# A change to a kernel

A Trainium2 kernel in raw Bass. Each change is traced through the code before it is run; then its result is given, and at the end why.

## The inputs

From the reference program:

~~~python
D_MODEL = 2048
BATCH = 1
SEQ = 256
DEPTH = 1
DEC_BATCH = 8
DEC_SEQ = 1
PAST_LEN = 256
PAGE_SIZE = 128
MIX_WIDTH = D_MODEL
ATT_WIDTH = MIX_WIDTH // 2
CONV_WIDTH = MIX_WIDTH - ATT_WIDTH
V_DIM = 128
N_ATT_HEADS = ATT_WIDTH // V_DIM
QK_HALF = V_DIM // 2
QK_DIM = 2 * QK_HALF
CONV_K = 3
N_GROUPS = 4
EXPERTS_PER_GROUP = 8
N_EXPERTS = N_GROUPS * EXPERTS_PER_GROUP
TOP_K = 2
D_EXPERT = D_MODEL // 4
MOE_BLOCK = 128
Q_BLOCK = 128
EPS = 1e-6
IN_COLS = 3 * ATT_WIDTH + 3 * CONV_WIDTH
kernel_name = "hybrid_diffattn_shortconv_hiermoe_step"
_drawn_inputs = setup_inputs
def setup_inputs(seed: int = 0) -> dict:
    key = jax.random.key(seed)
    ks = jax.random.split(key, 26)
    f32 = jnp.float32
    def nrm(k, shape, scale):
        return jax.random.normal(k, shape, f32) * scale
    n_pages = PAST_LEN // PAGE_SIZE
    n_used = DEC_BATCH * n_pages
    n_pool = n_used + max(1, n_used // 4)
    page_table = jax.random.permutation(ks[5], n_pool)[:n_used].reshape(DEC_BATCH, n_pages).astype(jnp.int32)
    return {
        "x_prompt": nrm(ks[0], (BATCH, SEQ, D_MODEL), 1.0),
        "x_sample": nrm(ks[1], (DEC_BATCH, DEC_SEQ, D_MODEL), 1.0),
        "cache_k": nrm(ks[2], (DEPTH, n_pool, PAGE_SIZE, N_ATT_HEADS, QK_DIM), 1.0),
        "cache_v": nrm(ks[3], (DEPTH, n_pool, PAGE_SIZE, N_ATT_HEADS, V_DIM), 1.0),
        "state_conv": nrm(ks[4], (DEPTH, DEC_BATCH, CONV_K - 1, CONV_WIDTH), 1.0),
        "page_table": page_table,
        "norm_mix": 1.0 + nrm(ks[6], (DEPTH, D_MODEL), 0.02),
        "w_in": nrm(ks[7], (DEPTH, D_MODEL, IN_COLS), D_MODEL ** -0.5),
        "g_q": 1.0 + nrm(ks[8], (DEPTH, QK_HALF), 0.02),
        "g_k": 1.0 + nrm(ks[9], (DEPTH, QK_HALF), 0.02),
        "lam_q1": nrm(ks[10], (DEPTH, QK_HALF), 0.1),
        "lam_k1": nrm(ks[11], (DEPTH, QK_HALF), 0.1),
        "lam_q2": nrm(ks[12], (DEPTH, QK_HALF), 0.1),
        "lam_k2": nrm(ks[13], (DEPTH, QK_HALF), 0.1),
        "g_sub": 1.0 + nrm(ks[14], (DEPTH, V_DIM), 0.02),
        "conv_w": nrm(ks[15], (DEPTH, CONV_K, CONV_WIDTH), CONV_K ** -0.5),
        "w_out": nrm(ks[16], (DEPTH, MIX_WIDTH, D_MODEL), MIX_WIDTH ** -0.5),
        "norm_ffn": 1.0 + nrm(ks[17], (DEPTH, D_MODEL), 0.02),
        "w_router_group": nrm(ks[18], (DEPTH, D_MODEL, N_GROUPS), D_MODEL ** -0.5),
        "b_router_group": nrm(ks[19], (DEPTH, N_GROUPS), 0.01),
        "w_router_expert": nrm(ks[20], (DEPTH, D_MODEL, N_EXPERTS), D_MODEL ** -0.5),
        "b_router_expert": nrm(ks[21], (DEPTH, N_EXPERTS), 0.01),
        "w_gate": nrm(ks[22], (DEPTH, N_EXPERTS, D_MODEL, D_EXPERT), D_MODEL ** -0.5),
        "w_up": nrm(ks[23], (DEPTH, N_EXPERTS, D_MODEL, D_EXPERT), D_MODEL ** -0.5),
        "w_down": nrm(ks[24], (DEPTH, N_EXPERTS, D_EXPERT, D_MODEL), D_EXPERT ** -0.5),
    }
def setup_inputs(seed=0):
    import zlib
    import numpy as np
    out = dict(_drawn_inputs(seed))
    spreads = {}
    factors = {'g_q': 3.228,
     'lam_q1': 5.193,
     'g_sub': 8.403,
     'b_router_group': 4.504,
     'b_router_expert': 26.83,
     'norm_ffn': 4.018}
    for name, (base, spread) in spreads.items():
        noise = np.random.default_rng([zlib.crc32(name.encode()), seed]).standard_normal(out[name].shape)
        drawn = base * np.exp(spread * noise) if base else spread * noise
        out[name] = __import__('jax').numpy.asarray(drawn.astype(out[name].dtype))
    for name, factor in factors.items():
        out[name] = (out[name] * factor).astype(out[name].dtype)
    return out
~~~

## The kernel

This version passes the check below. Parts that the changes do not touch are left out, as marked.

~~~python
from contextlib import ExitStack
import concourse.bass as bass
from concourse import mybir
F32 = mybir.dt.float32
I32 = mybir.dt.int32
ALU = mybir.AluOpType
ACT = mybir.ActivationFunctionType
AX = mybir.AxisListType
P = 128
D = 2048
KT = D // P
SEQ = 256
NB = 8
T = SEQ + NB
TT = 3
H = 8
HD = 128
HALF = HD // 2
ATT = H * HD
CONV = D - ATT
# ... lines 21 to 27 left out
F = D // 4
FC = F // P
# ... lines 30 to 32 left out
SLOTS = 8
UNIT = 4096
UC = UNIT // KT
TPU = UC // P
EG = 4
C = P // EG
NG = NE // EG
PASS_SLOTS = NE * C
MAXPASS = -(-T // C)
UPE = 6
UPG = UPE * EG
RG = 8
RE = RG + NE
FRONT = ([("q", u) for u in range(4)] + [("k", u) for u in range(4)] + [("v", u) for u in range(4)]
         + [("C", 0), ("X", 0), ("B", 0), ("QB", 0), ("KP", 0), ("KP", 1),
            ("C", 1), ("X", 1), ("B", 1), ("QB", 1), ("KP", 2),
            ("C", 2), ("X", 2), ("B", 2), ("KP", 3),
            ("C", 3), ("X", 3), ("B", 3)]
         + [("VP", u) for u in range(4)] + [("W", u) for u in range(8)])
NFRONT = len(FRONT)
COLUMN = {"q": 0, "k": ATT, "v": 2 * ATT, "B": 3 * ATT, "C": 3 * ATT + CONV, "X": 3 * ATT + 2 * CONV}
# ... lines 54 to 63 left out
PPU = 4
CONSTS = [("ident", P), ("ones", P), ("fold", C), ("blk", P), ("sel", H * NB), ("dist", SEQ), ("kpos", PAST),
          ("slope", 1), ("neg_c1", 1), ("c0", 1), ("valid", TT), ("kth", MAXPASS), ("eps", 1)]
CONST_AT, _n = {}, 0
for _name, _w in CONSTS:
    CONST_AT[_name] = (_n, _n + _w)
    _n += _w
NCONST = _n
LATE = [("iota", P), ("tri", P), ("base", NE), ("pad", 512 - 2 * P - NE)]
LATE_AT, _n = {}, 0
for _name, _w in LATE:
    LATE_AT[_name] = (_n, _n + _w)
    _n += _w
# ... lines 77 to 83 stand in the diff
        self.eng, self.sem, self.n, self.base = eng, sem, 0, 0
    def add(self, ins):
        ins.then_inc(self.sem, 1)
        self.n += 1
    def wait(self):
        self.eng.wait_ge(self.sem, self.base + self.n)
    def do(self, ins):
        self.add(ins)
        self.wait()
def build(nc, ins, outs):
    ctx = ExitStack()
    with ctx:
        def sb(name, shape, dt=F32):
            return ctx.enter_context(nc.sbuf_tensor(name, shape, dt))
        def sem(name):
            return ctx.enter_context(nc.semaphore(name))
        ring = sb("ring", [P, SLOTS, UNIT])
        xa = sb("xa", [P, TT, D])
        bc = sb("bc", [P, 2 * KT * T])
# ... lines 103 to 110 left out
        bank = [ctx.enter_context(nc.psum_tensor(f"bank{i}", [P, 512], F32)) for i in range(8)]
# ... lines 112 to 120 left out
        ident = const("ident")
        hT = bc[:, 0:KT * T].rearrange("p (k t) -> p k t", t=T)
        qkT = bc[:, KT * T:].rearrange("p (k t) -> p k t", t=T)
        vrow = xa[:, 0, :].rearrange("p (t c) -> p t c", t=2)
        qrows = xa[0:NB, 0, 0:ATT]
        tmp = xa[:, 1:3, :].rearrange("p a n -> p (a n)")
# ... lines 127 to 142 left out
        pvrows = xa[:, 0, 0:ATT]
# ... lines 144 to 169 left out
        rawrows = ring[:, SLOTS - 1, 0:256]
        lamraw = ring[:, SLOTS - 1, 256:256 + 4 * HALF]
        lamprod = ring[:, SLOTS - 1, 512:512 + HALF]
        sqjunk = ring[:, SLOTS - 2, 0:D]
        spread = ring[:, SLOTS - 2, D:D + TT * P].rearrange("p (t c) -> p t c", t=TT)
        rstdB = ring[:, SLOTS - 3, D:D + T]
        sqjunk2 = ring[:, SLOTS - 3, 0:D]
        xT = bc[:, 0:2 * KT * P].rearrange("p (t k c) -> p t k c", t=2, k=KT)
        yT = [bc[:, 6144 + T * i:6144 + T * i + T] for i in range(2)]
        junk_act = [bc[:, 7808 + P * t:7808 + P * (t + 1)] for t in range(TT)]
        wrv = bc[:, 6672:6672 + KT * RE].rearrange("p (k e) -> p k e", k=KT)
        logitsT = bc[0:RE, 7312:7312 + T]
        outrows = bc[:, 7576:7704]
        rbias = bc[:, 7704:7704 + RE]
        h2 = bc[:, 0:TT * D].rearrange("p (t d) -> p t d", t=TT)
        sel = bc[:, 6144:6528].rearrange("p (t s) -> p t s", t=TT)
        gate = bc[:, 6528:6912].rearrange("p (t s) -> p t s", t=TT)
        second = [late("tri"), late("pad")[:, 0:P], const("blk")]
# ... lines 188 to 193 stand in the diff
        ye = catf[:, D:2 * D]
        o[0] = 0
        def rt(n):
            o[0] += n
            return catf[:, D + o[0] - n:D + o[0]].rearrange("p (t e) -> p t e", t=TT)
        logits = rt(TT * RE)
        gs, w_n, ew = (rt(TT) for _ in range(3))
        goh, gex, geneg = (rt(TT * GROUPS) for _ in range(3))
        lem, oh1, oh2, work, slotmap = (rt(TT * NE) for _ in range(5))
        gtop, etop, gat, eat = (rt(TT * 8) for _ in range(4))
        ranki = rt(TT * NE).rearrange("p t e -> p (t e)").bitcast(I32)
        bothf = catf[:, D + o[0]:D + o[0] + 4 * NE]
        both = bothf[:, 0:TT * NE].rearrange("p (t e) -> p t e", t=TT)
        o[0] += 4 * NE
        gidx = catf[:, D + o[0]:D + o[0] + TT * 8].bitcast(mybir.dt.uint32).rearrange("p (t e) -> p t e", t=TT)
        o[0] += TT * 8
        eidx = catf[:, D + o[0]:D + o[0] + TT * 8].bitcast(mybir.dt.uint32).rearrange("p (t e) -> p t e", t=TT)
        o[0] += TT * 8
        cmax = catf[:, D + o[0]:D + o[0] + 1]
        cpass = catf[:, D + o[0] + 1:D + o[0] + 2]
        cwork = catf[:, D + o[0] + 2:D + o[0] + 2 + MAXPASS]
        assert D + o[0] + 2 + MAXPASS <= KT * T
        pos1, pos2, w1, w2 = (route[:, TT * i:TT * i + TT] for i in range(4))
        slot_full = [sem(f"slot_full{i}") for i in range(SLOTS)]
# ... lines 218 to 282 left out
        y_added = sem("y_added")
# ... lines 284 to 286 left out
        h2_ready = sem("h2_ready")
        wr_ready = sem("wr_ready")
        logits_copied = sem("logits_copied")
        logits_T = sem("logits_T")
        ssq_sum = sem("ssq_sum")
        s_pv_copied = sem("s_pv_copied")
        s_picked = sem("s_picked")
        s_whole = sem("s_whole")
        router = sem("router")
        gex_ready = sem("gex_ready")
        gexed = sem("gexed")
        assigned = sem("assigned")
        ranked = sem("ranked")
        routed = sem("routed")
# ... lines 301 to 306 stand in the diff
        g_done = sem("g_done")
        u_done = sem("u_done")
        g_copied = sem("g_copied")
        u_copied = sem("u_copied")
        folded = sem("folded")
        silu_done = sem("silu_done")
        act_ready = sem("act_ready")
        unit_used = sem("unit_used")
        down_done = sem("down_done")
        ye_act = sem("ye_act")
        ye_dve = sem("ye_dve")
        mixed = sem("mixed")
        mix_added = sem("mix_added")
# ... lines 320 to 331 left out
        def arrived(eng, unit):
            s, value = front_at[unit]
            eng.wait_ge(slot_full[s], value)
# ... lines 335 to 346 left out
        def _(sp):
            w_in = ins["w_in"].rearrange("l (k p) n -> (l p) k n", p=P)
            w_out = ins["w_out"].rearrange("l (k p) n -> (l p) k n", p=P)
            xp = ins["x_prompt"].rearrange("o (t p) d -> (o t) p d", p=P)
            for t in range(2):
                sp.dma_start(xa[:, t, :], xp[t]).then_inc(x_in[t], 16)
            sp.dma_start(pages[:, :], ins["page_table"].rearrange("(o b) g -> o (b g)", o=1)).then_inc(pages_in, 16)
            n_vecs = [0]
            def vec(dst, src):
                sp.dma_start(dst, src).then_inc(vecs_in, 16)
                n_vecs[0] += 1
            vec(rawrows[3 * CT + KT:3 * CT + 2 * KT, 0:P], ins["norm_mix"].rearrange("l (k p) -> (l k) p", p=P))
            vec(gffn, ins["norm_ffn"].rearrange("l (p k) -> (l p) k", k=KT))
            for c in range(2):
                vec(gqk[c * HALF:(c + 1) * HALF, 0:1], ins["g_q"].rearrange("l (d o) -> (l d) o", o=1))
                vec(gqk[c * HALF:(c + 1) * HALF, 1:2], ins["g_k"].rearrange("l (d o) -> (l d) o", o=1))
            vec(gsub[:, 0:1], ins["g_sub"].rearrange("l (d o) -> (l d) o", o=1))
            for i, name in enumerate(("lam_q1", "lam_k1", "lam_q2", "lam_k2")):
                vec(lamraw[:, i * HALF:(i + 1) * HALF], ins[name].partition_broadcast(P).rearrange("p l d -> p (l d)"))
            vec(rawrows[3 * CT:3 * CT + KT, 0:P], ins["norm_ffn"].rearrange("l (k p) -> (l k) p", p=P))
            vec(rawrows[0:3 * CT, 0:P], ins["conv_w"].rearrange("l j (i p) -> (l j i) p", p=P))
            vec(rawrows[:, P:2 * P], ins["state_conv"].rearrange("l b j (i p) -> (l b j i) p", p=P))
            assert n_vecs[0] == VECS
            sp.wait_ge(vecs_in, VECS * 16)
            sp.wait_ge(consts_in, 16)
            for n, (kind, u) in enumerate(FRONT):
                s = slot_of(n)
                if n == SLOTS - 3:
                    sp.wait_ge(h_ready, KT)
                    sp.wait_ge(act_step, 1)
                if n >= SLOTS:
                    used_wait(sp, n - SLOTS)
                if kind == "W":
                    sp.dma_start(ring[:, s, :].rearrange("p (k c) -> p k c", k=KT),
                                 w_out[:, :, u * UC:(u + 1) * UC]).then_inc(slot_full[s], 16)
                elif kind == "QB":
                    sp.wait_ge(q_stored, 16)
                    sp.dma_start(ring[:, s, :].rearrange("p (b c) -> p b c", b=4),
                                 qrows_dram[4 * u:4 * u + 4, :].partition_broadcast(P)).then_inc(slot_full[s], 16)
                elif kind in ("KP", "VP"):
                    if (kind, u) == ("KP", 0):
                        sp.wait_ge(pages_in, 16)
                    pool_rows = ins["cache_k" if kind == "KP" else "cache_v"].rearrange("l n s h c -> (l n) s (h c)")
                    for i in range(PPU):
                        j = u * PPU + i
                        page = sp.value_load(pages[0:1, j:j + 1], min_val=0, max_val=pool_rows.shape[0] - 1)
                        sp.dma_start(ring[:, s, i * ATT:(i + 1) * ATT],
                                     pool_rows[bass.ds(page, 1), :, :].rearrange("o s c -> s (o c)")
                                     ).then_inc(slot_full[s], 16)
                else:
                    c0 = COLUMN[kind] + u * UC
                    sp.dma_start(ring[:, s, :].rearrange("p (k c) -> p k c", k=KT),
# ... lines 399 to 413 stand in the diff
                    sp.wait_ge(unit_used, it * (3 * EG) + (3 * j + i // 2 + 1))
                else:
                    sp.wait_ge((g_done, u_done, down_done)[i // 2], it * EG + (j + 1))
            def group(g, it):
                for j in range(EG):
                    for i in range(UPE):
                        m = j * UPE + i
                        s = slot_of(NFRONT + m)
                        expert_used(m - SLOTS, it)
                        stream_unit(g, j, i, s)
            for m in range(UPG):
                s = slot_of(NFRONT + m)
                j, i = divmod(m, UPE)
                if m < SLOTS:
                    used_wait(sp, NFRONT + m - SLOTS)
# ... lines 429 to 431 left out
            with sp.Fori(1, NG) as g:
                group(g, g)
            sp.wait_ge(routed, 1)
            npass = sp.value_load(npass_sb[0:1, 0:1], min_val=1, max_val=MAXPASS)
            with sp.If(npass > 1):
                with sp.Fori(1, npass) as r:
                    with sp.Fori(0, NG) as g:
                        group(g, r * NG + g)
            with sp.Else():
                pass
            y = outs["y_prompt"].rearrange("o (t p) d -> (o t) p d", p=P)
            every = npass * (NG * MIXES)
            for t, a, b in ((0, 0, 1024), (1, 0, 1024), (2, 0, D), (0, 1024, 2048), (1, 1024, 1536), (1, 1536, 2048)):
                sp.wait_ge(mix_added, every + (MIX_ORDER.index((t, b // 512 - 1 if t < 2 else None)) + 1))
                if t < 2:
                    sp.dma_start(y[t][:, a:b], xa[:, t, a:b]).then_inc(y_stored, 16)
                else:
                    for n in range(4):
                        sp.dma_start(outs["y_sample"].rearrange("b o d -> b (o d)")[:, n * 512:(n + 1) * 512],
                                     xa[n * C:n * C + NB, 2, 0:512]).then_inc(y_stored, 16)
            sp.wait_ge(y_stored, 144)
            sp.wait_ge(state_stored, 16)
            sp.wait_ge(stored[0], STORED[0] + 16)
            sp.wait_ge(stored[1], STORED[1] + 16 * NB)
        @block.tensor
        def _(pe):
# ... lines 458 to 460 left out
            for k in range(KT):
                if k >= len(XBANKS):
                    pe.wait_ge(xT_copied, k - len(XBANKS) + 1)
                for t in range(TT):
                    m = pe.transpose(x_bank(k)[:, P * t:P * t + P], xa[:, t, k * P:(k + 1) * P], ident)
                m.then_inc(h_T, 1)
                if k == len(XBANKS) - 1:
                    pe.wait_ge(vecs_in, VECS * 16)
                    nr = 3 * CT + 2 * KT
                    pe.transpose(bank[7][:, 0:nr], rawrows[0:nr, 0:P], ident[0:nr, 0:nr])
                    pe.transpose(bank[7][:, P:2 * P], rawrows[:, P:2 * P], ident).then_inc(raw_T, 1)
# ... lines 472 to 476 left out
            def bank_free(n):
# ... lines 478 to 484 left out
                s, value = {"q": (qk_ready, i + 1), "k": (qk_ready, H + i + 1), "v": (v_copied, i + 1),
                            "C": (c_copied, i + 1), "X": (u_ready, i + 1), "B": (conv_ready, i + 1),
                            "W": (y_copied, i + 1)}[kind]
                pe.wait_ge(s, value)
            def tile(n):
# ... lines 490 to 493 left out
                w = ring[:, front_at[unit][0], :].rearrange("p (k c) -> p k c", k=KT)
                order = range(KT)
                src = hT
                if kind == "W":
                    order = [*range(H, KT), *range(H)]
                    src = cat
                for n_k, k in enumerate(order):
# ... lines 501 to 506 left out
                    m = pe.matmul(bank[n % 3][:, 0:T], w[:, k, (i % TPU) * P:(i % TPU + 1) * P], src[:, k, :],
# ... lines 508 to 514 left out
            def rows(t):
                src = qkT[:, t, :] if t < 2 * H else vT[t % 2]
# ... lines 517 to 522 left out
                if t >= H:
                    for i in range(2):
                        pe.transpose(bank[4][:, i * P:i * P + P], src[:, i * P:i * P + P], ident)
                pe.transpose(bank[4][0:NB, 2 * P:3 * P], src[:, SEQ:T], ident).then_inc(rows_T, 1)
# ... lines 527 to 542 left out
            def head_turn(h):
# ... lines 544 to 546 left out
                pe.transpose(bank[7][:, 0:P], diff[:, 2 * P:3 * P], ident)
                pe.transpose(bank[7][:, P:2 * P], diff[:, 0:P], ident)
                pe.transpose(bank[7][:, 2 * P:3 * P], diff[:, P:2 * P], ident).then_inc(diff_T, 1)
# ... lines 550 to 555 left out
            def sample_rows():
                pe.wait_ge(page_sum, NPAGES)
                pe.wait_ge(biased, H)
                for g in range(NPG):
                    pe.transpose(bank[5][:, g * PAGE:(g + 1) * PAGE],
                                 keysc[:, g, :, :, :].rearrange("p c h b -> p (c h b)"), ident)
                pe.wait_ge(self_ready, 1)
                pe.matmul(bank[6][:, 0:1], selfqk, const("ones")[:, 0:1], start=True, stop=True).then_inc(s_T, 1)
            def sample_keys():
                pe.wait_ge(s_probs, 1)
                for g in range(NPG):
                    pe.matmul(bank[6][:, g * H * NB:(g + 1) * H * NB], rowsc[:, g * PAGE:(g + 1) * PAGE], const("sel"),
                              start=True, stop=True)
                pe.matmul(bank[6][:, 2 * H * NB:3 * H * NB], const("ones"), selfsel, start=True, stop=True).then_inc(s_pair, 1)
            def sample_pv():
                pe.wait_ge(s_pair_copied, 2)
                pe.wait_ge(rows_out, 3 * H)
                for b in range(NB):
# ... lines 574 to 576 left out
                    for g in range(NPG):
                        page = ((b % 2) * NPG + g) * ATT
                        for half in range(2):
                            m = pe.matmul(bank[4 + half][C * (b % 4):C * (b % 4 + 1), :], pairw[:, g, b, :],
                                          ring[:, front_at[("VP", u)][0], page + half * 512:page + (half + 1) * 512],
                                          start=b < 4 and g == 0, stop=b >= 4 and g == NPG - 1, skip_group_check=True)
                    if b % 2:
                        m.then_inc(s_pv, 1)
            def sample_pick():
                pe.wait_ge(s_pv_copied, 2)
                pe.wait_ge(o_rooted, H)
                pick = ident.rearrange("p (j r h) -> p h r j", j=4, h=H)
# ... lines 589 to 617 left out
            pe.transpose(bank[5][0:(2 + NB) * CT, 0:P], stash, ident).then_inc(stash_T, 1)
            def y_turn(j):
# ... lines 620 to 627 left out
                for t in range(2):
                    pe.transpose(b[:, t * P:(t + 1) * P], yT[j % 2][:, t * P:(t + 1) * P], ident)
                pe.transpose(b[0:NB, 2 * P:3 * P], yT[j % 2][:, SEQ:T], ident)
# ... lines 631 to 641 left out
            for t in range(TT):
                n = P if t < 2 else NB
                m = pe.transpose(bank[5][0:n, t * RE:(t + 1) * RE], logitsT[:, t * P:t * P + n], ident[0:RE, 0:RE])
# ... lines 645 to 654 left out
            with pe.Fori(0, npass) as r:
                with pe.Fori(0, NG) as g:
                    it = r * NG + g
                    def weights(j, i):
                        m = j * UPE + i
                        s = slot_of(NFRONT + m)
                        before = sum(slot_of(NFRONT + x) == s for x in range(m + 1))
                        pe.wait_ge(slot_full[s], it * (16 * UPG // SLOTS) + (front_total[s] + 16 * before))
                        return ring[:, s, :]
                    def unit_products(j, b, i):
                        w = weights(j, 2 * b + i).rearrange("p (k f) -> p k f", f=F)
                        for k in range(8):
                            c = k % 4
# ... lines 668 to 687 stand in the diff
                    for t in range(TT):
                        m = pe.transpose(bank[3][:, t * P:(t + 1) * P], gate[:, t, :], ident)
                    m.then_inc(gate_T, 1)
                    pe.wait_ge(gateT_copied, it + 1)
                    def mix(x):
                        t, n = MIX_ORDER[x]
                        if x >= 3:
                            pe.wait_ge(mix_added, it * MIXES + (x - 3 + 1 + MIXES))
                        to = bank[5 + x % 3]
                        if t < 2:
                            m = pe.matmul(to[:, :], gateT[:, t, :], ye[:, n * 512:(n + 1) * 512], start=True, stop=True)
                        else:
                            for n in range(4):
                                m = pe.matmul(to[n * C:(n + 1) * C, :], gateT[:, 2, 0:C], ye[:, n * 512:(n + 1) * 512],
                                              start=True, stop=True, skip_group_check=True)
                        m.then_inc(mixed, 1)
                    for j in range(EG):
                        e = it * EG + j
                        def fold(x, src, copied):
                            pe.wait_ge(copied, e + 1)
                            for c in range(FC):
                                m = pe.matmul(bank[3][:, (x * FC + c) * C:(x * FC + c + 1) * C], src[:, c::FC], const("fold"),
                                              start=True, stop=True)
                            return m
                        if j >= 1:
                            unit_products(j, 0, 0)
                            unit_products(j, 0, 1)
                        unit_products(j, 1, 0)
                        fold(0, g_sb, g_copied)
# ... lines 717 to 737 stand in the diff
            act.dma_start(consts[:, :], ins["consts"]).then_inc(consts_in, 16)
            act.wait_ge(x_in[0], 16)
            A(sqjunk, xa[:, 0, :], ACT.Square, accum_out=ssum[:, 0:1]).then_inc(sums1, 1)
            act.wait_ge(x_in[2], 16)
            act.wait_ge(sums1, 1)
            A(sqjunk, xa[:, 2, :], ACT.Square, accum_out=ssum[:, 2:3]).then_inc(sums1, 1)
            act.wait_ge(consts_in, 16)
            act.wait_ge(sums1, 2)
            act.wait_ge(sums1_dve, 1)
            A(srstd[:, 0:TT], ssum[:, 0:TT], ACT.Sqrt, bias=const("eps"), scale=1.0 / D).then_inc(sqrt1, 1)
            for k in range(KT):
                act.wait_ge(h_T, k + 1)
                A(cat[:, k, :], x_bank(k)[:, 0:T], ACT.Copy).then_inc(xT_copied, 1)
                if k == len(XBANKS) - 1:
                    act.wait_ge(raw_T, 1)
                    A(rawT, bank[7][:, 0:3 * CT + 2 * KT], ACT.Copy)
                    A(prevT, bank[7][:, P:2 * P], ACT.Copy).then_inc(raw_copied, 1)
# ... lines 755 to 758 left out
            A(lamv[:, 0:2], lamv[:, 0:2], ACT.Exp).then_inc(act_step, 1)
            n_stored = [0, 0]
            def square(t):
# ... lines 762 to 764 left out
                A(sq[t % 2], bank[t % 3][:, 0:T], ACT.Square).then_inc(squared, 1)
            def root(t):
# ... lines 767 to 769 left out
                A(rstd[t % 2], bank[3][:, 0:T], ACT.Sqrt, bias=const("eps")).then_inc(rooted, 1)
            def copy_v(h):
# ... lines 772 to 775 left out
                A(vT[t % 2], bank[t % 3][:, 0:T], ACT.Copy)
                A(vTs[:, h * NB:(h + 1) * NB], bank[t % 3][:, SEQ:T], ACT.Copy).then_inc(v_copied, 1)
            def rows_outgoing(t):
                stage, s = kvstage[t % 2], stored[t % 2]
                cols = slice((t % H) * HD, (t % H + 1) * HD)
                act.wait_ge(rows_T, t + 1)
                if t < H:
                    A(qrows[:, cols], bank[4][0:NB, 2 * P:3 * P], ACT.Copy).then_inc(rows_out, 1)
# ... lines 784 to 794 left out
                if t >= 2 * H:
                    A(vrow[:, :, cols], bank[4][:, 0:2 * P].rearrange("p (t c) -> p t c", t=2), ACT.Copy).then_inc(v_rows, 1)
                else:
                    A(stage[:, 0:2 * P], bank[4][:, 0:2 * P], ACT.Copy)
                A(stage[0:NB, 2 * P:3 * P], bank[4][0:NB, 2 * P:3 * P], ACT.Copy).then_inc(rows_out, 1)
                act.wait_ge(rows_out, t + 1)
                name = "k" if t < 2 * H else "v"
                src = stage[:, 0:2 * P].rearrange("p (t c) -> p t c", t=2) if t < 2 * H else vrow[:, :, cols]
                if t >= 2 * H:
                    act.wait_ge(v_rows, t - 2 * H + 1)
                act.dma_start(outs[name + "_prompt"].rearrange("l o (t p) h d -> p (l o t) (h d)", p=P)[:, :, cols],
                              src).then_inc(s, 16)
                act.dma_start(outs[name + "_sample"].rearrange("l b o h d -> (l b o) (h d)")[:, cols],
                              stage[0:NB, 2 * P:3 * P]).then_inc(s, 16)
                n_stored[t % 2] += 32
            def head_root(h, cols=SEQ):
# ... lines 811 to 813 left out
                A(ord_[:, 0:cols], bank[3 if h < H else 4][:, 0:cols], ACT.Sqrt, bias=const("eps"), scale=1.0 / HD).then_inc(o_rooted, 1)
            for n in range(NIN):
# ... lines 816 to 819 left out
                elif (n - BCX) % 3 == 0:
# ... lines 821 to 824 left out
                    A(ctmp, bank[n % 3][:, 0:T], ACT.Copy).then_inc(c_copied, 1)
# ... lines 826 to 832 left out
                if stage == 0 and 0 <= h < H:
                    act.wait_ge(biased, h + 1)
                    for x in range(4):
                        a, b = ((0, 256), (256, 512), (512, 640), (640, 768))[x]
                        A(prob[:, a:b], prob[:, a:b], ACT.Exp, bias=nmax[:, x:x + 1], accum_out=esum[:, x:x + 1]).then_inc(exped, 1)
                if stage == 1 and 0 <= h < H:
                    act.wait_ge(diff_T, h + 1)
                    A(diffT, bank[7][:, 0:3 * P], ACT.Copy).then_inc(diffT_copied, 1)
                if stage == 2 and 0 <= h < H:
                    act.wait_ge(pv, h + 1)
                    A(osq, bank[7][:, 0:SEQ], ACT.Square).then_inc(o_squared, 1)
                if n == SAMPLE0:
                    act.wait_ge(s_biased, 1)
                    A(rowsc, rowsc, ACT.Exp, bias=nmax[:, 0:1], accum_out=esum[:, 0:1]).then_inc(s_exped, 1)
                if n == SAMPLE0 + 3:
                    act.wait_ge(s_whole, 1)
                    A(osq[:, 0:H * NB], osamp[:, 0:H * NB], ACT.Square).then_inc(o_squared, 1)
# ... lines 850 to 854 left out
            for part, ks in enumerate((slice(0, 2), slice(2, KT))):
                act.dma_start(xT[:, :, ks, :], xT_dram[:, :, ks, :]).then_inc(xT_in[part], 16)
            act.wait_ge(stash_T, 1)
            A(outrows[0:(2 + NB) * CT, :], bank[5][0:(2 + NB) * CT, 0:P], ACT.Copy).then_inc(stash_out, 1)
# ... lines 859 to 864 left out
            def row_squares(j):
# ... lines 866 to 868 left out
                for t in range(TT):
                    ins_ = A(junk_act[t], xa[:, t, j * P:(j + 1) * P], ACT.Square, accum_out=ssq[:, t, j:j + 1])
# ... lines 871 to 875 left out
            A(logitsT, bank[6][0:RE, 0:T], ACT.Copy).then_inc(logits_copied, 1)
            row_squares(KT - 1)
            act.wait_ge(ssq_sum, 1)
            act.wait_ge(stored[0], STORED[0] + 16)
            act.wait_ge(stored[1], STORED[1] + 16 * NB)
            A(srstd[:, 0:TT], ssum[:, 0:TT], ACT.Sqrt, bias=const("eps"), scale=1.0 / D).then_inc(sqrt2, 1)
            act.wait_ge(gex_ready, 1)
            A(gex, gex, ACT.Exp).then_inc(gexed, 1)
            A(ew, ew, ACT.Exp).then_inc(gexed, 1)
            for n in range(1, 4):
                A(xa[n * C:n * C + NB, 2, 0:512], xa[0:NB, 2, n * 512:(n + 1) * 512], ACT.Copy).then_inc(xs_moved, 1)
            act.wait_ge(routed, 1)
            npass = act.value_load(npass_sb[0:1, 0:1], min_val=1, max_val=MAXPASS)
# ... lines 889 to 894 stand in the diff
                        act.wait_ge(g_done, it * EG + (j + 1))
# ... lines 896 to 909 stand in the diff
            st = Steps(dve, dve_step)
            dve.wait_ge(x_in[1], 16)
            V.tensor_tensor_reduce(sqjunk2, xa[:, 1, :], xa[:, 1, :], 1.0, 0.0, ALU.mult, ALU.add, ssum[:, 1:2]
                                   ).then_inc(sums1_dve, 1)
            dve.wait_ge(sqrt1, 1)
            st.do(V.reciprocal(srstd[:, 0:TT], srstd[:, 0:TT]))
            for t in range(TT):
                ins_ = V.tensor_scalar(spread[:, t, :], ident, srstd[:, t:t + 1], None, ALU.mult)
            ins_.then_inc(spread_ready, 1)
            dve.wait_ge(factors, 1)
# ... lines 920 to 946 left out
            def page(j):
# ... lines 948 to 950 left out
                src = ring[:, s, (j % PPU) * ATT:(j % PPU + 1) * ATT].rearrange("p (h c d) -> p h c d", h=H, c=2)
                V.tensor_reduce(keysc[:, g, :, :, b].rearrange("p c h -> p h c"), src, AX.X, ALU.add).then_inc(page_sum, 1)
# ... lines 953 to 1001 left out
            def self_scores():
                st.do(V.memset(selfqk, 0.0))
                for c in range(2):
                    q = slice(c * HALF, (c + 1) * HALF)
# ... lines 1006 to 1011 left out
            def sample_max():
# ... lines 1013 to 1020 left out
                V.tensor_scalar(selfsel, const("sel"), rowsc[:, PAST:PAST + 1], None, ALU.mult).then_inc(s_probs, 1)
# ... lines 1022 to 1029 left out
            def sample_copy():
# ... lines 1031 to 1033 left out
                for half in range(2):
                    V.tensor_copy(pvrows[:, half * 512:(half + 1) * 512], bank[4 + half][:, :]).then_inc(s_pv_copied, 1)
# ... lines 1036 to 1078 left out
            for j in range(KT + 1):
# ... lines 1080 to 1089 left out
                if j >= 1:
                    dve.wait_ge(y_T, j)
                    b = bank[3 + (j - 1) % 2]
                    cols = slice((j - 1) * P, j * P)
                    V.tensor_copy(xa[:, 0:2, cols], b[:, 0:2 * P].rearrange("p (t c) -> p t c", t=2))
                    V.tensor_copy(xa[0:NB, 2, cols], b[0:NB, 2 * P:3 * P]).then_inc(y_added, 1)
# ... lines 1096 to 1147 left out
            V.memset(esum[:, 0:1], 0.0).then_inc(mix_added, MIXES)
# ... lines 1149 to 1151 left out
            st.do(V.tensor_scalar(ranki, ranki, C - 1, None, ALU.bitwise_and))
# ... lines 1153 to 1161 left out
            def select():
                for t in range(TT):
                    st.add(V.tensor_scalar(second[t], iota, pos2[:, t:t + 1], None, ALU.is_equal))
                    st.add(V.tensor_scalar(sel[:, t, :], iota, pos1[:, t:t + 1], srstd[:, t:t + 1], ALU.is_equal, ALU.mult))
                st.wait()
                for t in range(TT):
                    ins_ = V.scalar_tensor_tensor(sel[:, t, :], second[t], srstd[:, t:t + 1], sel[:, t, :], ALU.mult, ALU.add)
                    if t < TT - 1:
                        st.add(ins_)
                    else:
                        ins_.then_inc(sel_ready, 1)
# ... lines 1173 to 1177 left out
            with dve.Fori(0, npass) as r:
                with dve.Fori(0, NG) as g:
                    it = r * NG + g
                    st.base = it * LOOP_STEPS
                    for t in range(TT):
                        st.add(V.tensor_scalar(gate[:, t, :], iota, pos1[:, t:t + 1], w1[:, t:t + 1], ALU.is_equal, ALU.mult))
                    st.wait()
                    for t in range(TT):
                        ins_ = V.scalar_tensor_tensor(gate[:, t, :], second[t], w2[:, t:t + 1], gate[:, t, :], ALU.mult, ALU.add)
                        if t < TT - 1:
                            st.add(ins_)
                        else:
                            ins_.then_inc(gate_ready, 1)
                    st.wait()
# ... lines 1192 to 1199 stand in the diff
                        dve.wait_ge(u_done, it * EG + (j + 1))
                        V.tensor_copy(u_sb, bank[1][:, :]).then_inc(u_copied, 1)
# ... lines 1202 to 1215 stand in the diff
                        dve.wait_ge(mixed, it * MIXES + (x + 1))
                        V.tensor_tensor(xa[:, t, cols], xa[:, t, cols], bank[5 + x % 3][:, :], ALU.add).then_inc(mix_added, 1)
            assert st.n - before == LOOP_STEPS, st.n - before
        @block.gpsimd
        def _(pool):
            G = nc.gpsimd
            G.memset(xa[:, 2, :], 0.0).then_inc(x_clear, 1)
            pool.wait_ge(x_clear, 1)
            xs = ins["x_sample"].rearrange("b o d -> b (o d)")
            pool.dma_start(xa[0:NB, 2, :], xs).then_inc(x_in[2], 16)
            pool.dma_start(outs["conv_sample"][0, :, 0, :], ins["state_conv"][0, :, 1, :]).then_inc(state_stored, 16)
            pool.wait_ge(h_T, KT)
            G.memset(qz, 0.0).then_inc(qz_zero, 1)
            pool.wait_ge(qz_zero, 1)
            def split_q(h):
# ... lines 1231 to 1233 left out
                G.tensor_copy(qz[0:HALF, 0, :], qkT[0:HALF, h, 0:SEQ]).then_inc(qz_zero, 1)
                pool.wait_ge(qz_zero, h + 2)
                G.tensor_copy(qz[HALF:P, 1, :], qkT[HALF:P, h, 0:SEQ]).then_inc(qz_ready, 1)
                pool.wait_ge(qz_ready, h + 1)
            def multiply_page(j):
# ... lines 1239 to 1245 left out
                kp = ring[:, s, (j % PPU) * ATT:(j % PPU + 1) * ATT]
                G.tensor_tensor(kp, kp, ring[:, sq_, (b % 4) * ATT:(b % 4 + 1) * ATT], ALU.mult).then_inc(page_mul, 1)
# ... lines 1248 to 1258 left out
            G.memset(wrv, 0.0).then_inc(wr_zero, 1)
            G.memset(rbias, FAR).then_inc(wr_zero, 1)
            pool.wait_ge(wr_zero, 2)
            pool.dma_start(wrv[:, :, 0:GROUPS], ins["w_router_group"].rearrange("l (k p) e -> (l p) k e", p=P)).then_inc(wr_in, 16)
            pool.dma_start(wrv[:, :, RG:], ins["w_router_expert"].rearrange("l (k p) e -> (l p) k e", p=P)).then_inc(wr_in, 16)
            pool.dma_start(rbias[:, 0:GROUPS], ins["b_router_group"].partition_broadcast(P).rearrange("p l e -> p (l e)")
                           ).then_inc(wr_in, 16)
            pool.dma_start(rbias[:, RG:], ins["b_router_expert"].partition_broadcast(P).rearrange("p l e -> p (l e)")
                           ).then_inc(wr_in, 16)
            pool.wait_ge(wr_in, 64)
            G.tensor_tensor(wrv, wrv, gffnT.unsqueeze(2).to_broadcast([P, KT, RE]), ALU.mult).then_inc(wr_ready, 1)
            pool.wait_ge(o_ready, H + 1)
            G.memset(xa[:, 2, :], 0.0).then_inc(x2_zero, 1)
            pool.dma_start(consts[:, late0:late0 + 512], ins["late"]).then_inc(late_in, 16)
            pool.wait_ge(tile_done, NIN)
            G.memset(h2[:, 2, :], 0.0).then_inc(h2_zero, 1)
# ... lines 1275 to 1283 stand in the diff
LOOP_STEPS = 3 * TT + 2 * (TT - 1) + 1
def _constants():
    import numpy as np
    c = np.zeros((P, NCONST), np.float32)
    def put(name, x):
        a, b = CONST_AT[name]
        c[:, a:b] = x
    r = np.arange(P)
    put("ident", np.eye(P))
    put("ones", 1.0)
    put("fold", np.tile(np.eye(C), (EG, 1)))
    put("blk", np.kron(np.eye(2), np.ones((HALF, HALF))) / HALF)
    put("sel", np.tile(np.eye(H * NB), (2, 1)))
# ... lines 1297 to 1303 left out
    put("kth", C * np.arange(MAXPASS)[None, :])
# ... lines 1305 to 1311 left out
    put_late("base", C * np.arange(NE)[None, :])
    return {"consts": c, "late": late}
_OUTS = [("y_prompt", (1, SEQ, D)), ("y_sample", (NB, 1, D)), ("k_prompt", (1, 1, SEQ, H, HD)),
         ("v_prompt", (1, 1, SEQ, H, HD)), ("conv_prompt", (1, 1, 2, CONV)), ("k_sample", (1, NB, 1, H, HD)),
         ("v_sample", (1, NB, 1, H, HD)), ("conv_sample", (1, NB, 2, CONV))]
def kernel(**inputs):
# ... lines 1318 to 1322 left out
    ins = {name: nc.dram_tensor(f"in_{name}", a.shape, mybir.dt.from_np(a.dtype), kind="ExternalInput").ap()
           for name, a in arrays.items()}
    outs = {name: nc.dram_tensor(f"out_{name}", shape, F32, kind="ExternalOutput").ap() for name, shape in _OUTS}
    build(nc, ins, outs)
    r = run_bass_kernel_spmd(nc, [{f"in_{name}": a for name, a in arrays.items()}], core_ids=[0])
    return tuple(r.results[0][f"out_{name}"] for name, _ in _OUTS)
~~~

## The check

Each version is built for the chip and then run in the instruction-level simulator with its race detector on. The run must end, and the outputs must be finite and agree with the reference within bounds. A version can fail by a data race, a semaphore race, a deadlock, NaN or inf, wrong values, a read of memory that it has not written, or a refusal by the build. The simulator fills memory that was never written with NaN and refuses most reads of bytes that still belong to an earlier tile.

## Change 1, to the kernel above

~~~diff
--- before.py
+++ after.py
@@ -77,7 +77,7 @@
 SLOPES = [2.0 ** (-8.0 * (h + 1) / H) for h in range(H)]
 MIX_ORDER = [(0, 0), (0, 1), (1, 0), (1, 1), (2, None), (0, 2), (0, 3), (1, 2), (1, 3)]
 MIXES = len(MIX_ORDER)
-AHEAD = 4
+AHEAD = MIX_ORDER.index((2, None))
 XBANKS = (3, 4, 5, 6, 1)
 class Steps:
     def __init__(self, eng, sem):
@@ -188,6 +188,7 @@
         gateT = bc[:, 6912:7296].rearrange("p (t s) -> p t s", t=TT)
         g_sb = bc[:, 7296:7808]
         u_sb = bc[:, 7808:8320]
+        xrow = [g_sb, u_sb]
         actT = bc[:, 8320:8448].rearrange("p (c s) -> p c s", c=FC)
         catf = cat[:, :, :].rearrange("p k t -> p (k t)")
         xeT = catf[:, 0:D].rearrange("p (k s) -> p k s", k=KT)
@@ -301,6 +302,8 @@
         sel_ready = sem("sel_ready")
         gate_ready = sem("gate_ready")
         gathered = sem("gathered")
+        xrow_copied = sem("xrow_copied")
+        xe_T = sem("xe_T")
         xe_ready = sem("xe_ready")
         gate_T = sem("gate_T")
         gateT_copied = sem("gateT_copied")
@@ -399,15 +402,11 @@
                                  w_in[:, :, c0:c0 + UC]).then_inc(slot_full[s], 16)
             wg = ins["w_gate"].rearrange("l (g j) (p k) f -> (l g) p j (k f)", j=EG, k=KT)
             wu = ins["w_up"].rearrange("l (g j) (p k) f -> (l g) p j (k f)", j=EG, k=KT)
-            wd = ins["w_down"].rearrange("l (g j) (p k) d -> (l g) p j k d", j=EG, k=FC)
+            wd = ins["w_down"].rearrange("l (g j) (p k) d -> (l g) p j (k d)", j=EG, k=FC)
             def stream_unit(g, j, i, s):
                 half = i % 2
-                if i < 4:
-                    src = (wg, wu)[i // 2][bass.ds(g, 1), :, j, half * UNIT:(half + 1) * UNIT].rearrange("o p n -> p (o n)")
-                    sp.dma_start(ring[:, s, :], src).then_inc(slot_full[s], 16)
-                else:
-                    src = wd[bass.ds(g, 1), :, j, :, half * (D // 2):(half + 1) * (D // 2)].rearrange("o p k d -> p (o k) d")
-                    sp.dma_start(ring[:, s, :].rearrange("p (k d) -> p k d", k=FC), src).then_inc(slot_full[s], 16)
+                src = (wg, wu, wd)[i // 2][bass.ds(g, 1), :, j, half * UNIT:(half + 1) * UNIT].rearrange("o p n -> p (o n)")
+                sp.dma_start(ring[:, s, :], src).then_inc(slot_full[s], 16)
             def expert_used(m, it):
                 j, i = divmod(m, UPE)
                 if i % 2 == 0:
@@ -668,20 +667,37 @@
                             m = pe.matmul(bank[b][c * C:(c + 1) * C, :], xeT[:, 8 * i + k, j * C:(j + 1) * C], w[:, k, :],
                                           start=i == 0 and k < 4, stop=i == 1 and k >= 4, skip_group_check=True)
                         m.then_inc((unit_used, (g_done, u_done)[b])[i], 1)
-                    pe.wait_ge(sel_ready, it + 1)
-                    pe.wait_ge(h2_ready, 2 * KT)
-                    pe.wait_ge(mix_added, it * MIXES + 7)
-                    for q in range(4):
+                    def gather(q):
+                        if q == 0:
+                            pe.wait_ge(sel_ready, it + 1)
+                            pe.wait_ge(h2_ready, 3 * KT)
+                        if q == 1:
+                            pe.wait_ge(mix_added, it * MIXES + 7)
                         if q >= 2:
+                            pe.wait_ge(xrow_copied, it * 4 + (q - 1))
+                        for t in range(TT):
+                            m = pe.matmul(bank[4 + q % 2][:, :], sel[:, t, :], h2[:, t, q * 512:(q + 1) * 512],
+                                          start=t == 0, stop=t == TT - 1)
+                        m.then_inc(gathered, 1)
+                    def rows_turn(q):
+                        if q < 2:
+                            pe.wait_ge(mix_added, it * MIXES + 8 + q)
+                        else:
                             pe.wait_ge(xe_ready, it * 4 + (q - 1))
-                        for k in range(4 * q, 4 * q + 4):
-                            for t in range(TT):
-                                m = pe.matmul(bank[4 + q % 2][:, (k % 4) * P:(k % 4 + 1) * P], h2[:, t, k::KT], sel[:, t, :],
-                                              start=t == 0, stop=t == TT - 1)
-                        m.then_inc(gathered, 1)
-                        if q == 1:
-                            pe.wait_ge(xe_ready, it * 4 + 2)
-                            unit_products(0, 0, 0)
+                        pe.wait_ge(xrow_copied, it * 4 + (q + 1))
+                        for c in range(4):
+                            m = pe.transpose(bank[6 + q % 2][:, c * P:(c + 1) * P], xrow[q % 2][:, c * P:(c + 1) * P], ident)
+                        m.then_inc(xe_T, 1)
+                    gather(0)
+                    gather(1)
+                    rows_turn(0)
+                    gather(2)
+                    rows_turn(1)
+                    pe.wait_ge(xe_ready, it * 4 + 2)
+                    unit_products(0, 0, 0)
+                    gather(3)
+                    rows_turn(2)
+                    rows_turn(3)
                     pe.wait_ge(xe_ready, it * 4 + 4)
                     unit_products(0, 0, 1)
                     pe.wait_ge(gate_ready, it + 1)
@@ -717,21 +733,22 @@
                         unit_products(j, 1, 1)
                         fold(1, u_sb, u_copied).then_inc(folded, 1)
                         pe.wait_ge(act_ready, e + 1)
+                        if j >= 1:
+                            pe.wait_ge(ye_act, it * (EG * 2) + 2 * j)
+                            pe.wait_ge(ye_dve, it * (EG * 2) + 2 * j)
                         for i in range(2):
-                            if j >= 1:
-                                pe.wait_ge(ye_act, it * (EG * 4) + (4 * j - 2 + 2 * i))
-                                pe.wait_ge(ye_dve, it * (EG * 4) + (4 * j - 2 + 2 * i))
-                            w = weights(j, 4 + i).rearrange("p (c n d) -> p c n d", c=FC, n=4)
-                            for c in range(FC):
+                            w = weights(j, 4 + i).rearrange("p (c n d) -> p c n d", c=FC // 2, n=4)
+                            for c in range(FC // 2):
                                 for n in range(4):
-                                    m = pe.matmul(bank[2 + 2 * i][n * C:(n + 1) * C, 0:256], actT[:, c, :], w[:, c, n, :],
-                                                  start=c == 0, stop=c == FC - 1, skip_group_check=True)
+                                    m = pe.matmul(bank[2][n * C:(n + 1) * C, :], actT[:, i * FC // 2 + c, :], w[:, c, n, :],
+                                                  start=i == 0 and c == 0, stop=i == 1 and c == FC // 2 - 1, skip_group_check=True)
                             m.then_inc((unit_used, down_done)[i], 1)
-                    for i in range(2):
-                        pe.wait_ge(ye_act, it * (EG * 4) + (EG * 4 - 2 + 2 * i))
-                        pe.wait_ge(ye_dve, it * (EG * 4) + (EG * 4 - 2 + 2 * i))
-                        for x in (range(AHEAD), range(AHEAD, MIXES))[i]:
-                            mix(x)
+                    pe.wait_ge(ye_act, it * (EG * 2) + EG * 2)
+                    for x in range(AHEAD):
+                        mix(x)
+                    pe.wait_ge(ye_dve, it * (EG * 2) + EG * 2)
+                    for x in range(AHEAD, MIXES):
+                        mix(x)
         @block.scalar
         def _(act):
             A = nc.scalar.activation
@@ -889,6 +906,11 @@
             with act.Fori(0, npass) as r:
                 with act.Fori(0, NG) as g:
                     it = r * NG + g
+                    for q in range(4):
+                        act.wait_ge(gathered, it * 4 + (q + 1))
+                        if q >= 2:
+                            act.wait_ge(xe_T, it * 4 + (q - 1))
+                        A(xrow[q % 2], bank[4 + q % 2][:, :], ACT.Copy).then_inc(xrow_copied, 1)
                     act.wait_ge(gate_T, it + 1)
                     A(gateT, bank[3][:, 0:TT * P].rearrange("p (t s) -> p t s", t=TT), ACT.Copy).then_inc(gateT_copied, 1)
                     for j in range(EG):
@@ -896,14 +918,10 @@
                         A(g_sb, bank[0][:, :], ACT.Copy).then_inc(g_copied, 1)
                         act.wait_ge(folded, it * EG + (j + 1))
                         A(actT, bank[3][:, 0:P].rearrange("p (c s) -> p c s", c=FC), ACT.Silu).then_inc(silu_done, 1)
-                        for i in range(2):
-                            if i == 0:
-                                act.wait_ge(unit_used, it * (3 * EG) + (3 * j + 3))
-                            else:
-                                act.wait_ge(down_done, it * EG + (j + 1))
-                            for n in range(2):
-                                A(ye[j * C:(j + 1) * C, i * 1024 + n * 256:i * 1024 + (n + 1) * 256],
-                                  bank[2 + 2 * i][n * C:(n + 1) * C, 0:256], ACT.Copy).then_inc(ye_act, 1)
+                        act.wait_ge(down_done, it * EG + (j + 1))
+                        for n in range(2):
+                            A(ye[j * C:(j + 1) * C, n * 512:(n + 1) * 512], bank[2][n * C:(n + 1) * C, :], ACT.Copy
+                              ).then_inc(ye_act, 1)
         @block.vector
         def _(dve):
             V = nc.vector
@@ -1192,8 +1210,8 @@
                     dve.wait_ge(gate_ready, it + 1)
                     st.do(V.tensor_scalar(route[:, 0:2 * TT], route[:, 0:2 * TT], -float(P), None, ALU.add))
                     for q in range(4):
-                        dve.wait_ge(gathered, it * 4 + (q + 1))
-                        V.tensor_tensor(xeT[:, 4 * q:4 * q + 4, :], bank[4 + q % 2][:, :].rearrange("p (k s) -> p k s", k=4),
+                        dve.wait_ge(xe_T, it * 4 + (q + 1))
+                        V.tensor_tensor(xeT[:, 4 * q:4 * q + 4, :], bank[6 + q % 2][:, :].rearrange("p (k s) -> p k s", k=4),
                                         gffn[:, 4 * q:4 * q + 4].unsqueeze(2).to_broadcast([P, 4, P]), ALU.mult).then_inc(xe_ready, 1)
                     select()
                     for j in range(EG):
@@ -1202,14 +1220,10 @@
                         dve.wait_ge(silu_done, it * EG + (j + 1))
                         V.tensor_tensor(actT, actT, bank[3][:, P:2 * P].rearrange("p (c s) -> p c s", c=FC), ALU.mult
                                         ).then_inc(act_ready, 1)
-                        for i in range(2):
-                            if i == 0:
-                                dve.wait_ge(unit_used, it * (3 * EG) + (3 * j + 3))
-                            else:
-                                dve.wait_ge(down_done, it * EG + (j + 1))
-                            for n in range(2, 4):
-                                V.tensor_copy(ye[j * C:(j + 1) * C, i * 1024 + n * 256:i * 1024 + (n + 1) * 256],
-                                              bank[2 + 2 * i][n * C:(n + 1) * C, 0:256]).then_inc(ye_dve, 1)
+                        dve.wait_ge(down_done, it * EG + (j + 1))
+                        for n in range(2, 4):
+                            V.tensor_copy(ye[j * C:(j + 1) * C, n * 512:(n + 1) * 512], bank[2][n * C:(n + 1) * C, :]
+                                          ).then_inc(ye_dve, 1)
                     for x in range(MIXES):
                         t, n = MIX_ORDER[x]
                         cols = slice(n * 512, (n + 1) * 512) if t < 2 else slice(0, 512)
@@ -1275,9 +1289,11 @@
             pool.wait_ge(h2_zero, 1)
             for j in range(KT):
                 pool.wait_ge(y_added, j + 1)
-                cols = slice(j * P, (j + 1) * P)
-                G.tensor_copy(h2[:, 0:2, cols], xa[:, 0:2, cols]).then_inc(h2_ready, 1)
-                G.tensor_copy(h2[0:NB, 2, cols], xa[0:NB, 2, cols]).then_inc(h2_ready, 1)
+                step = P // KT
+                for t in range(TT):
+                    n = P if t < 2 else NB
+                    G.tensor_copy(h2[0:n, t, :].rearrange("p (k q) -> p q k", k=KT)[:, j * step:(j + 1) * step, :],
+                                  xa[0:n, t, j * P:(j + 1) * P].rearrange("p (q k) -> p q k", k=KT)).then_inc(h2_ready, 1)
     return nc
 VECS = 14
 STORED = (32 * H, 32 * H)
~~~

### Trace

1. The diff, hunk by hunk.
 - `AHEAD` becomes `MIX_ORDER.index((2, None))`, which is 4, as before.
 - `xrow = [g_sb, u_sb]`: bc columns 7296:7808 and 7808:8320.
 - New semaphores `xrow_copied` and `xe_T`.
 - `wd` and `stream_unit`: the down weights stream as contiguous halves of `(k d)` into the ring.
 - PE: `gather(q)` into banks 4/5, `rows_turn(q)` transposes into banks 6/7, and `h2_ready` is waited to 3*KT.
 - PE: down products accumulate in bank 2 only; new `ye_act` and `ye_dve` counts.
 - ACT: `xrow` copies, and `ye` copies of 512 columns.
 - DVE: `xeT` is read from banks 6/7 after `xe_T`; `ye` copies of 512 columns.
 - Pool: `h2` is written in a permuted column order, three copies per j.

2. Down weights. `(p k)` with k=FC=4 puts 4*2048 = 8192 floats on a partition. Half 0 is k=0,1 and half 1 is k=2,3. PE views a unit as c=2, n=4, d=512 and takes `actT[:, i * FC // 2 + c, :]`: i=0 gives 0,1 and i=1 gives 2,3. The indices agree. Each output is 32 partitions by 512 fp32, exactly one bank. `start` is set only at i=0, c=0, once per quadrant n, and the Trainium skill's PSUM page makes the zero region bank × quadrant, so the four n groups do not clear one another.

3. `ye` counts. ACT increments `ye_act` twice per j, for n=0,1; DVE increments `ye_dve` twice, for n=2,3. Before j=1 of iteration 0, PE waits for 2 and 2, which frees bank 2. At the end it waits for 8. Mixes 0..3 read ye columns 0:1024, ACT's half, after `ye_act` 8. Mixes 4..8 follow `ye_dve` 8, and mix 4 uses all four column blocks. This closes.

4. Gather arithmetic. The output of `sel[:, t, :]` against `h2[:, t, q*512:(q+1)*512]` is [slot, 512]. Column k*128+p must hold model feature p*16+k, because gate weights use `(p k)` and the old code read `k::KT`. Pool's view `"p (k q) -> p q k"` with j: source column j*128 + q*16 + k goes to h2 column k*128 + 8j + q. Feature (8j+q)*16+k lands at k*128+(8j+q), as needed. Four 128-column transposes then give [p, slot] for k=4q..4q+3. The final contents are right, provided the source and the timing are.

5. Banks 4..7. Is bank 5 free for `gather(1)`? Initial `mix_added` is 9. At it=1 the wait is 16, the seventh mix, x=6, the last on bank 5. `rows_turn(0)` waits 17 (x=7, bank 6) and `rows_turn(1)` waits 18 (x=8, bank 7). Bank 4 takes no mixes and no longer takes down products. `gather(2)` waits `xrow_copied` 1 and `gather(3)` waits 2; `rows_turn(2)` waits `xe_ready` 1 and `rows_turn(3)` waits 2. The later mixes come after `xe_ready` 4. All ordered.

6. Deadlock? PE issues gather 0, gather 1, turn 0 (needs copy 1), gather 2 (needs copy 1), turn 1 (copy 2), then `xe_ready` 2. ACT's copy of q=2 needs `xe_T` 1, from turn 0. DVE's first two `xeT` writes need `xe_T` 1 and 2. Then gather 3 (copy 2), turn 2 (copy 3), turn 3 (copy 4; ACT needs `xe_T` 2). No cycle.

7. `xrow` against its aliases. ACT writes `g_sb` for j=0 after `g_done`, which PE reaches after turn 2; DVE writes `u_sb` after `u_done`, which follows turn 3. In the next iteration, `gathered` follows all folds on PE, which had waited for `g_copied` and `u_copied`. First use follows `sel_ready`, so routing temporaries such as `logitsT` (7312..) are behind it as far as the printed lines show.

8. Pool count: 16*3 = 48 = 3*KT, matching the new wait. Every copy names SBUF only.

9. Pool's destination during its loop. `h2` is `bc[:, 0:TT * D]`, so h2[:, t, d] sits at t*2048+d. Also `xT = bc[:, 0:2 * KT * P]` as `(t k c)`: xT[:, t, k, c] sits at t*2048 + k*128 + c. The two are the same bytes. Who uses xT then? ACT issues `act.dma_start(xT[:, :, ks, :], xT_dram[:, :, ks, :])` before the output projection, in parts k=0..1 and k=2..15. The original xa has been overwritten (`vrow`, `tmp`, `pvrows` alias it), and `V.tensor_copy(xa[:, 0:2, cols], b[...])` copies without adding, so the residual has to enter from xT before the turn of block j.

10. Does the old pool loop respect that? On `y_added` ≥ j+1 it wrote h2[:, 0:2, j*128:(j+1)*128], exactly xT[:, 0:2, j, :], a block already consumed because xa block j was made from it. The overlay depended on this one-to-one match.

11. The new loop at j=0, after `y_added` ≥ 1: for t=0 it writes columns k*128 + 0..7 for every k from 0 to 15. That includes xT[:, 0, 2..15, 0:8]. DVE increments `y_added` to 1 in its iteration j=1, so blocks from about k=2 on are still to be read. At j=7 the pool writes offsets 56..63 of every block, with blocks above about 8 unread. At j=15 all are consumed. The writes start too early for every block but the first ones.

12. Could another wait hold the pool back? Its waits here are `tile_done` NIN, `h2_zero` and `y_added` j+1. `tile_done` NIN covers the input tiles only, and `y_added` j+1 says nothing of block j+2. Could the reader take all of xT before block 0 is turned? `yT` has two buffers of T columns, the product banks rotate over three, and W tiles wait on `y_copied`, so residual use is spread over j. The reading instruction itself stands in left-out lines (620-627 or 1080-1089), so its engine is not shown, but its place in the j order is forced by those buffers.

13. Consequence. Pool's strided write of xT[:, t, k>=2, 0:8] and the later read of the same block have no semaphore between them. Engines run independently, and the Trainium skill's architecture overview calls unsynchronised access to the same memory a real hazard. The values would be damaged too, since untransposed data replaces transposed residual, but the unordered pair comes first. The xT load itself precedes through `xT_in` for consumed blocks only; its second part, k=2..15, may also be unordered with the first pool write.

14. Weighing. Banks, counts, weight layout and the final h2 permutation hold. The one fault is the permuted `G.tensor_copy` into `h2`, which breaks the in-place hand-over from xT, on every schedule at j=0. The forecast is a data race on bc columns 0:4096, with wrong residual values behind it. The remaining doubt is the unprinted xT reader.

Verdict before the run: it fails with a data race (chance of passing: 7 in 100).

### Result

The version failed with a data race.

~~~text
RaceCondition: Single-core race (core 0)
WRITE(bc) without proper synchronization with prior op WRITE(bc) that updates xT_in1 to 16, but this WRITE only waited on xT_in1 >= 0. The prior op is SDMA packets on HWDGE queue of Activation (qActDynamicHW) engines 0,1,2,3,4,5,6,7,8,9,10,11,12,13,14,15 (#37 on engine 0).
Prior Instruction I-3510 : ACT DMACopy out=[dt.float32@bc_set+256:[[8448, 128], [2048, 2], [1, 1792]]] in=[dt.float32@xT_scratch_set+256:[[2048, 256], [1, 1], [1, 1792]]] queue=qActDynamicHW mode=Copy oob_is_err=True cce_op=AluOpType.bypass single_packet=False ant_dge_precooked=False  update:S[xT_in1]+=16
Current Instruction I-4681 :  PL TensorCopy wait:S[y_added]>=1 out=[dt.float32@bc_set:[[8448, 128], [1, 8], [128, 16]]] in=[dt.float32@xa_set:[[6144, 128], [1, 128]]]  update:S[h2_ready]++1
~~~

## Trying a fix

Steps 11 and 13 found it. I-4681, Pool's j=0 copy (stride 128, 16 blocks), waits only `y_added` 1 and overwrites blocks 2 to 15, loaded by I-3510 under `xT_in1`. Every copy spans all blocks, so the repair must make the first wait for `y_added` KT.

~~~diff
--- before.py
+++ after.py
@@ -1288,6 +1288,6 @@
             G.memset(h2[:, 2, :], 0.0).then_inc(h2_zero, 1)
             pool.wait_ge(h2_zero, 1)
+            pool.wait_ge(y_added, KT)
             for j in range(KT):
-                pool.wait_ge(y_added, j + 1)
                 step = P // KT
                 for t in range(TT):
~~~

The sixteenth `y_added` increment follows every block's turn, so all residual blocks in xT have been read and the load behind them has landed. The loop still makes 48 `h2_ready` increments. PE's only printed wait on them stands in `gather(0)`, after all turns, so no cycle shows. What remains is a left-out wait on `h2_ready`, or a fault in the new `xrow` and bank hand-overs that this race hid; both look unlikely. Chance of passing: 86 in 100.

The patched version passed the check.

The pass confirms that waiting for `y_added` KT suffices in the simulator; the patched version was not run on a chip. It cures the race and keeps the change, giving up the overlap of Pool's copies with the turns. "Every copy spans all blocks" is false: the `t=2` copies lie past xT and wait needlessly. "must make" is too strong: PE's gather read could permute instead. That all blocks have been read rests on left-out lines.

## Why change 1 failed

The rule comes from the message and the Trainium skill's DMA page: data has landed only at the full semaphore count. The old loop wrote only block j after `y_added` j+1; likely the residual use of blocks 2 on waits for `xT_in[1]`, and that protected it. A chip is exposed to harm too: a late load would overwrite `h2`, and an early Pool write damages residual blocks not yet used (likely, not run).

The trace in hindsight. The forecast of a data race was right; the wrong values behind it were not shown. Steps 9 to 11 decided it. Step 13 puts the later read of `xT` first and adds the load as one that "may also be unordered"; the reported pair is that load, which alone suffices for the race. Step 9's "The two are the same bytes" holds for t=0 and t=1 only: the t=2 part of `h2` lies past `xT`. Steps 10 to 13 infer the residual read from left-out lines, and step 12 takes the meaning of `tile_done` NIN unseen. The patched version keeps the banks, counts and down layout of steps 2 to 7 and the permuted copy and count of steps 4 and 8, so its pass supports them together.

To carry over. When a copy into a buffer that overlays one still being loaded or consumed changes which blocks a step writes, check that each step is ordered after the load and the last use of every block it now touches, by its own wait or through a chain of waits.
